# A change to a kernel

A Trainium2 kernel in raw Bass. Each change is traced through the code before it is run; then its result is given, and at the end why.

## The inputs

From the reference program:

~~~python
D_MODEL = 1024
BATCH = 1
SEQ = 256
DEPTH = 2
N_EVEN = (DEPTH + 1) // 2
N_ODD = DEPTH // 2
A_WIDTH = D_MODEL // 2
A_GROUP = 128
A_GROUPS = A_WIDTH // A_GROUP
A_CHUNK = 128
LN_EPS = 1e-5
B_WIDTH = D_MODEL // 2
B_HEAD = 64
B_HEADS = B_WIDTH // B_HEAD
LORA_W = 64
LORA_A = 64
LORA_G = 128
GN_EPS = 64e-5
SHIFT_W = 3 * B_WIDTH + LORA_W + LORA_A + LORA_G
EVEN_IN = 2 * A_WIDTH + SHIFT_W
C_HEAD = 64
C_HEADS = D_MODEL // C_HEAD
C_PATTERNS = ((128, 1), (512, 4), (2048, 16))
Q_BLOCK = 128
NEG_INF = -1e30
D_FF = 2816
CONV_WIDTH = 3
RMS_EPS = 1e-6
N_EVEN_2 = (DEPTH + 1) // 2
N_ODD_2 = DEPTH // 2
N_SUB = 3
FFN_RES = 0.5
D_FF_2 = ((8 * D_MODEL // 3 + 127) // 128) * 128
POOL_WINDOWS = (2, 4, 8, 16)
POOL_GROUPS = len(POOL_WINDOWS)
POOL_DIM = D_MODEL // 2
POOL_GROUP_DIM = POOL_DIM // POOL_GROUPS
D_SSM = D_MODEL
SSD_HEADDIM = 64
SSD_HEADS = D_SSM // SSD_HEADDIM
SSD_GROUPS = 2
D_STATE = 128
CONV_K = 4
CONV_DIM = D_SSM + 2 * SSD_GROUPS * D_STATE
def setup_inputs(seed=0):
    out = dict(first_inputs(seed))
    for name, value in second_inputs(seed + 1).items():
        if name != "x":
            out[name + "_2"] = value
    for name, value in third_inputs(seed + 2).items():
        if name != "x":
            out[name + "_3"] = value
    return out
def setup_inputs(seed=0):
    import zlib
    import numpy as np
    out = dict(_drawn_inputs(seed))
    spreads = {}
    factors = {'ev_ln_g': 5.213,
     'ev_ln_b': 4.75,
     'ev_b_s': 3.521,
     'ev_w2': 6.523,
     'ev_a0': 2.914,
     'ev_k_k': 8.0,
     'ev_k_a': 6.025,
     'ev_gn_g': 6.441,
     'ev_gn_b': 5.47,
     'od_norm': 8.0,
     'pool_scale_2': 5.388,
     'ssd_conv_b_2': 6.823,
     'ssd_d_2': 6.97,
     'ssd_norm_g_2': 3.486,
     'mla_q_norm_g_2': 8.0,
     'mla_kv_norm_g_2': 7.605,
     'gla_out_norm_3': 3.205,
     'conv_b_3': 4.033}
    for name, (base, spread) in spreads.items():
        noise = np.random.default_rng([zlib.crc32(name.encode()), seed]).standard_normal(out[name].shape)
        drawn = base * np.exp(spread * noise) if base else spread * noise
        out[name] = jnp.asarray(drawn.astype(out[name].dtype))
    for name, factor in factors.items():
        out[name] = (out[name] * factor).astype(out[name].dtype)
    return out
~~~

## The kernel

This version passes the check below. Parts that the changes do not touch are left out, as marked.

~~~python
from contextlib import ExitStack
import numpy as np
import concourse.bass as bass
from concourse import mybir
F32 = mybir.dt.float32
F32R = mybir.dt.float32r
I32 = mybir.dt.int32
ALU = mybir.AluOpType
ACT = mybir.ActivationFunctionType
P = 128
T = 256
NCH = T // P
D = 1024
KD = D // P
DFF = 2816
KF = DFF // P
TILES = 16
UNIT = TILES * P
SLOTS = 3
HALF_E = float(np.exp(-0.5))
# ... lines 21 to 27 left out
STAGES = ['ev', 'ffn0', 'dil', 'ffn1', 'fin1', 'ffn2', 'ssd', 'ffn3', 'ffn4', 'mla', 'ffn5', 'fin2', 'gla', 'ffn6', 'fin3']
BASE = {}
UNITS = 0
for _n, _k, _c in STREAM:
    BASE[_n] = UNITS
# ... lines 33 to 50 left out
CCOL = {}
# ... lines 52 to 56 left out
EPS_COL = {1e-6: 0, 1e-5: 1, 64e-5: 2}
# ... lines 58 to 75 left out
    bias = np.where(many > 0, np.log(np.maximum(many, 1)) * 8.0, -1e30)
    out["dil"] = np.concatenate([bias[:P, :P], bias[P:]], 1)
    bias = np.where(d >= 0, 0.0, -1e30)
# ... lines 79 to 88 left out
    out["ssd"] = np.concatenate([np.tile(cnt, (P, 1)), sel.reshape(P, -1)], 1)
# ... lines 90 to 109 left out
def three_blocks(nc, dram, out, counts):
    S = Steps(counts)
    stack = ExitStack()
    with stack:
        def sb(name, shape, dt=F32):
            return stack.enter_context(nc.sbuf_tensor(name, shape, dt))
        def sem(name):
            return stack.enter_context(nc.semaphore(name))
        ring = sb("ring", [P, SLOTS, UNIT])
        w_hi = sb("w_hi", [P, SLOTS, UNIT], F32R)
        w_lo = sb("w_lo", [P, SLOTS, UNIT], F32R)
        x = sb("x", [P, KD, T])
        hf = sb("hf", [P, KD, T])
        root = sb("root", [P, 3])
        rtok = sb("rtok", [P, 2])
        rms = sb("rms", [P, T])
        rstd = sb("rstd", [P, T])
        vec = sb("vec", [P, NVEC])
        const = sb("const", [P, NCONST])
        mod = sb("mod", [P, 144])
        modg = sb("modg", [P, 48])
# ... lines 131 to 133 left out
        with ExitStack() as over:
            zs = over.enter_context(nc.sbuf_tensor("zs", [P, 2, 2, T], F32))
            acc = over.enter_context(nc.sbuf_tensor("acc", [P, 2, 2, T], F32))
            sil = over.enter_context(nc.sbuf_tensor("sil", [P, 2, T], F32))
            gf = over.enter_context(nc.sbuf_tensor("gf", [P, 2, T], F32))
            g_hi = over.enter_context(nc.sbuf_tensor("g_hi", [P, KF, T], F32R))
            g_lo = over.enter_context(nc.sbuf_tensor("g_lo", [P, KF, T], F32R))
        with ExitStack() as over:
            over.enter_context(nc.sbuf_tensor("below", [P, mixed_size - 8 * T], F32))
            e_hi = over.enter_context(nc.sbuf_tensor("e_hi", [P, 4, T], F32R))
            e_lo = over.enter_context(nc.sbuf_tensor("e_lo", [P, 4, T], F32R))
        with ExitStack() as over:
            p_hi = over.enter_context(nc.sbuf_tensor("p_hi", [P, KD, T], F32R))
            over.enter_context(nc.sbuf_tensor("below_a", [P, T], F32))
            a_hi = over.enter_context(nc.sbuf_tensor("a_hi", [P, 4, T], F32R))
# ... lines 149 to 157 stand in the diff
        lo_ready = [sem(f"lo_ready{i}") for i in range(SLOTS)]
        z_free = sem("z_free")
        taps_done, silu_done, g_done = sem("taps_done"), sem("silu_done"), sem("g_done")
        ghi_done, glo_done = sem("ghi_done"), sem("glo_done")
# ... lines 162 to 167 left out
        def after(name):
            return steps[name.split(":")[0]], S.at(name)
        def step(name):
            S.mark(name)
            return steps[name.split(":")[0]], 1
# ... lines 173 to 176 left out
        def V(name, j=0, n=1):
            return vec[:, VCOL[name] + j:VCOL[name] + j + n]
# ... lines 179 to 182 left out
        def carve(off, *shape):
            n = int(np.prod(shape))
            assert off + n <= mixed_size, (off, shape)
            v = mix[:, off:off + n]
            if len(shape) == 1:
                return v
            names = "abcde"[:len(shape)]
            return v.rearrange(f"p ({' '.join(names)}) -> p {' '.join(names)}", **dict(zip(names[1:], shape[1:])))
        ones, ident, blk64, tri = C("ones"), C("ident"), C("blk64"), C("tri", 256)
        eps_at = {e: const[:, CCOL["eps"] + j:CCOL["eps"] + j + 1] for e, j in EPS_COL.items()}
# ... lines 193 to 202 left out
        def hi(act, n, i=0):
            if not isinstance(i, int) or n < UNITS:
                act.wait_ge(w_full[n % SLOTS], 16 * (n // SLOTS + 1) + i * 16)
                if n >= SLOTS:
                    act.wait_ge(unit_done, n - SLOTS + 1 + i * 3)
                act.activation(w_hi[:, n % SLOTS], ring[:, n % SLOTS], ACT.Copy).then_inc(hi_ready, 1)
        def lo(dve, n, i=0):
            if not isinstance(i, int) or n < UNITS:
                dve.wait_ge(hi_ready, n + 1 + i * 3)
                dve.tensor_tensor(w_lo[:, n % SLOTS], ring[:, n % SLOTS], w_hi[:, n % SLOTS],
                                  ALU.subtract).then_inc(lo_ready[n % SLOTS], 1)
# ... lines 214 to 221 left out
        def product(pe, o, w, a_hi, a_lo, first, last, **kw):
            pe.matmul(o, w[0], a_hi, start=first, stop=False, **kw)
            pe.matmul(o, w[0], a_lo, start=False, stop=False, **kw)
            return pe.matmul(o, w[1], a_hi, start=False, stop=last, **kw)
        def a_unit(pe, n, bank, i=0, blocks=2, ks=KD, parts=None):
            pe.wait_ge(lo_ready[n % SLOTS], n // SLOTS + 1 + i)
            s = n % SLOTS
            if parts:
# ... lines 230 to 236 left out
                for k in range(ks):
                    if k % 2 == 0:
                        pe.wait_ge(*after(f"dve:{parts}.lo{k // 2}"))
                    for b in range(2):
                        c, o = (2 * k + b) * P, ps[bank][:, b * T:(b + 1) * T]
                        done = pe.matmul(o, w_hi[:, s, c:c + P], h_lo[:, k], start=False, stop=b == 1 and k == ks - 1,
                                         skip_group_check=True)
# ... lines 244 to 263 left out
        def b_unit(pe, n, i, a_hi, a_lo, first, last, tag=None, far=False, banks=(2, 3, 4, 5)):
# ... lines 265 to 270 left out
            for kk, b in tiles:
                c = (8 * kk + b) * P
                done = product(pe, down_block(b, far, banks), (w_hi[:, s, c:c + P], w_lo[:, s, c:c + P]), a_hi(kk), a_lo(kk),
                               first and kk == 0 and (b % 2 == 0 or far and b == 7), last and kk == 1 and b % 2 == 1,
                               skip_group_check=True)
                if tag and kk == 1 and b in ((1, 3, 5, 6) if far else (1, 3, 5)):
                    done.then_inc(*step(f"pe:{tag}.b{b // 2}"))
            done.then_inc(unit_done, 1)
        def norm_act(act, tag, src, kb, size, eps, ready, shift=None, dst=0, split=True, between=None):
            norm_act_squares(act, tag, src, kb, eps, ready, dst)
            if between:
                between()
            norm_act_root(act, tag, size, eps)
            if split:
                norm_act_parts(act, tag, kb, shift, dst)
        def square_tiles(tag, kb):
            return [(0, 2), (2, 2), (4, 2), (6, 1), (7, 1)] if tag in STAGES else [(k, 2) for k in range(0, kb, 2)]
        def norm_act_squares(act, tag, src, kb, eps, ready, dst=0):
            for q, (k, n) in enumerate(square_tiles(tag, kb)):
                for w in ready(q):
                    act.wait_ge(*w)
# ... lines 292 to 297 stand in the diff
                           bias=eps_at[eps]).then_inc(*step(f"act:{tag}.rms"))
        def norm_act_parts(act, tag, kb, shift=None, dst=0):
            for k in range(kb):
                act.wait_ge(*after(f"dve:{tag}.h{k}"))
                src, dest = hf[:, dst + k], h_hi[:, dst + k]
                done = act.activation(dest, src, ACT.Copy) if shift is None else \
                    act.activation(dest, src, ACT.Identity, bias=shift(k))
                done.then_inc(*step(f"act:{tag}.hi{k}"))
        def norm_banks(tag):
            return (3, 5) if tag == "mla.kv" else (0, 7) if tag in STAGES else (6, 7)
        def norm_pool(pool, tag):
            for q in range(3):
                pool.wait_ge(*after(f"act:{tag}.sq{q}"))
                pool.tensor_tensor(hf[:, 2 * q], hf[:, 2 * q], hf[:, 2 * q + 1],
                                   ALU.add).then_inc(*step(f"pool:{tag}.pair{q}"))
# ... lines 313 to 315 left out
        def norm_pe(pe, tag, kb, dst=0):
            if tag not in STAGES:
                norm_pe_sums(pe, tag, kb, dst)
                norm_pe_over(pe, tag)
                return
            sums = ps[norm_banks(tag)[0]]
            for k, w in ((0, "pool:{}.pair0"), (2, "pool:{}.pair1"), (6, "act:{}.sq3"), (7, "act:{}.sq4"), (4, "pool:{}.pair2")):
                pe.wait_ge(*after(w.format(tag)))
                for c in range(NCH):
                    done = pe.matmul(sums[:, c:c + 1], hf[:, k, c * P:(c + 1) * P], ones[:, 0:1],
                                     start=k == 0 and c == 0, stop=k == 4 and c == 1, skip_group_check=True)
                if k == 0:
                    keep_warm(pe, 1)
            done.then_inc(*step(f"pe:{tag}.ss"))
            keep_warm(pe, 1)
            norm_pe_over(pe, tag)
            keep_warm(pe, 2)
# ... lines 333 to 341 left out
        def norm_pe_over(pe, tag):
            over = norm_banks(tag)[1]
# ... lines 344 to 347 left out
            done.then_inc(*step(f"pe:{tag}.over"))
        def norm_dve(dve, tag, src, kb, gain, shift=None, dst=0, split=True, to=None):
            norm_dve_root(dve, tag)
            norm_dve_parts(dve, tag, src, kb, gain, shift, dst, split, to)
        def norm_dve_root(dve, tag):
            dve.wait_ge(*after(f"act:{tag}.rms"))
            dve.reciprocal(rtok[:], root[:, 0:2]).then_inc(*step(f"dve:{tag}.rstd"))
        def norm_dve_parts(dve, tag, src, kb, gain, shift=None, dst=0, split=True, to=None):
            dve.wait_ge(*after(f"pe:{tag}.over"))
            rstd_over = ps[norm_banks(tag)[1]][:, 0:T]
            for k in range(kb):
                dve.scalar_tensor_tensor(out=hf[:, dst + k] if to is None else to[:, k], in0=src[:, k],
                                         scalar=gain(k), in1=rstd_over, op0=ALU.mult,
                                         op1=ALU.mult).then_inc(*step(f"dve:{tag}.h{k}"))
            for q in range(kb // 2 if split else 0):
                dve.wait_ge(*after(f"act:{tag}.hi{2 * q + 1}"))
                k = dst + 2 * q
                if shift is None:
                    done = dve.tensor_tensor(h_lo[:, k:k + 2], hf[:, k:k + 2], h_hi[:, k:k + 2], ALU.subtract)
                else:
                    for j in range(2):
# ... lines 369 to 378 stand in the diff
                    o = down_block(b, far)
                    if factor is None and n == 1:
                        done = dve.tensor_tensor(x[:, b], o, x[:, b], ALU.add)
                    elif factor is not None:
                        done = dve.scalar_tensor_tensor(out=x[:, b], in0=o, scalar=factor(b), in1=x[:, b],
                                                        op0=ALU.mult, op1=ALU.add)
                if factor is None and n == 2:
# ... lines 386 to 391 stand in the diff
            for l in range(count[name]):
                if waits[l]:
                    pe.wait_ge(*after(waits[l]))
                far = 2 * l >= KD
                end = l == count[name] - 1
                b_unit(pe, BASE[name] + l, 0, lambda kk: e_hi[:, 2 * l + kk - KD] if far else h_hi[:, (2 * l + kk + shift) % KD],
# ... lines 398 to 404 stand in the diff
                hi(act, BASE[name] + l + SLOTS)
        def b_stage_dve(dve, name, owed=0):
            for l in range(count[name] - owed):
# ... lines 408 to 421 left out
        def a_stage_pe(pe, name, parts, ch, by_token=0, half_last=False, ks=KD, before={}):
# ... lines 423 to 436 left out
        def a_stage_act(act, name, off, ch, tok=None, by_token=0, half_last=False, behind={}):
# ... lines 438 to 444 left out
            if half_last:
                n = b + ch - 1
                act.wait_ge(unit_done, n + 1)
                act.activation(mix[:, off + (ch - 1) * 512:off + (ch - 1) * 512 + T], ps[(n - b) % 3][:, 0:T],
                               ACT.Copy).then_inc(z_free, 1)
                hi(act, n + SLOTS)
            for l in range(ch, ch + by_token):
                act.wait_ge(unit_done, b + l + 1)
                act.activation(tok(l - ch), ps[l % 3][:].rearrange("p (c n) -> p c n", c=2),
                               ACT.Copy).then_inc(z_free, 1)
# ... lines 455 to 462 left out
                    behind[l]()
            dve.wait_ge(z_free, zbase[name] + count[name])
# ... lines 465 to 471 stand in the diff
            for b in range(2):
                done = dve.tensor_tensor_reduce(out=m_ring[:, j, b], in0=m_ring[:, j, b], in1=m_cs, scale=1.0, scalar=0.0,
                                                op0=ALU.mult, op1=ALU.add, accum_out=m_sum[:, 2 * j + b:2 * j + b + 1])
            done.then_inc(m_done, 1)
            if j == 1:
                dve.wait_ge(m_done, 2 * FFN_TURNS * f + 2 + i * 2)
                dve.tensor_tensor(mod[:, bass.ds(36 * f + i * 4, 4)], m_sum[:],
                                  vec[:, bass.ds(VCOL["mod_b_2"] + 36 * f + i * 4, 4)], ALU.add).then_inc(m_part, 1)
                dve.wait_ge(m_part, FFN_TURNS * f + 1 + i)
        def mod_gains(dve, l):
            for q in range(3):
                a, g = 72 * l + 24 * q, 24 * l + 8 * q
                dve.scalar_tensor_tensor(out=modg[:, g:g + 8], in0=mod[:, a + 8:a + 16], scalar=1.0,
                                         in1=V("norm_g_2", g, 8), op0=ALU.add, op1=ALU.mult)
# ... lines 486 to 491 stand in the diff
            up(2, b + 2, 0), up(3, b + 3, 0), down(0, b + 4, 0)
            turns = FFN_TURNS - 1
# ... lines 494 to 499 left out
        skew = nc.dram_tensor("bias_rows", (8, P, 384), F32, kind="Internal").ap()
        def ffn_pe(pe, name, parts):
# ... lines 502 to 513 stand in the diff
                       lambda kk: g_lo[:, 2 * j + kk] if isinstance(i, int) else g_lo[:, 2 * j + kk + 2 * i],
                       j == 0, j == 10, name if j == 10 else None, far=True)
            ffn_order(pe, name, up, down)
        def ffn_act(act, name):
            f = int(name[3:])
# ... lines 519 to 539 stand in the diff
                        hi(act, n + SLOTS, i)
                act.wait_ge(g_done, 22 * f + m + 1 + i * 2)
                dst = g_hi[:, m] if isinstance(i, int) else g_hi[:, m + 2 * i]
                act.activation(dst, gf[:, e], ACT.Copy).then_inc(ghi_done, 1)
                if m == KF - 1:
                    hi(act, n + SLOTS)
            def down(j, n, i):
                if j < 10:
                    hi(act, n + SLOTS, i)
                if j == 0 and name in ("ffn0", "ffn3"):
                    act.wait_ge(load_sem("c"), 16 if name == "ffn0" else 32)
                    act.activation(m_cs, m_cs, ACT.Silu).then_inc(*step(f"act:{name}.c"))
            ffn_order(act, name, up, down)
# ... lines 553 to 560 stand in the diff
                    dve.wait_ge(z_free, zbase[name] + m + 1 + i * 2)
                    for half in range(2):
                        dve.scalar_tensor_tensor(out=acc[:, e, half, 1:T], in0=zs[:, e, half, 0:T - 1],
                                                 scalar=vat("fcw" + name[3:], 44 + 22 * half + m + i * 2),
                                                 in1=acc[:, e, half, 1:T], op0=ALU.mult,
                                                 op1=ALU.add).then_inc(taps_done, 1)
                    for half in range(2):
                        dve.wait_ge(taps_done, k + half + 1 + i * 8)
                        dve.scalar_tensor_tensor(out=acc[:, e, half, 2:T], in0=zs[:, e, half, 0:T - 2],
# ... lines 570 to 576 stand in the diff
                    dve.wait_ge(glo_done, 22 * f + m - 1 + i * 2)
# ... lines 578 to 586 stand in the diff
                    mod_dve(dve, MODS[name], m - KF + 2, FFN_TURNS - 1)
                if name in dve_alone:
                    dve.wait_ge(ghi_done, 22 * f + m + 1 + i * 2)
                    dst, src = (g_lo[:, m], g_hi[:, m]) if isinstance(i, int) else (g_lo[:, m + 2 * i], g_hi[:, m + 2 * i])
                    dve.tensor_tensor(dst, gf[:, e], src, ALU.subtract).then_inc(glo_done, 1)
            def down(j, n, i):
                if name in dve_alone and j < 9:
# ... lines 594 to 599 stand in the diff
        def ffn_pool(pool, name):
            f = int(name[3:])
            def up(m, n, i):
                pool.wait_ge(ghi_done, 22 * f + m + 1 + i * 2)
                dst, src = (g_lo[:, m], g_hi[:, m]) if isinstance(i, int) else (g_lo[:, m + 2 * i], g_hi[:, m + 2 * i])
                pool.tensor_tensor(dst, gf[:, m % 2], src, ALU.subtract).then_inc(glo_done, 1)
# ... lines 606 to 609 left out
        def ffn_pool_owed(pool, n):
            if n < UNITS:
                pool.wait_ge(lo_ready[(n - 1) % SLOTS], (n - 1) // SLOTS + 1)
# ... lines 613 to 1045 left out
        def ev_dve(dve):
# ... lines 1047 to 1124 left out
            for j in range(2):
# ... lines 1126 to 1131 left out
                if j == 0:
                    dve.wait_ge(*after("dve:ev.shift"))
                dve.tensor_tensor(ev_oc[:, s], ev_oc[:, s], ev_bonus[:, s], ALU.add).then_inc(*step(f"dve:ev.ob{j}"))
                dve.wait_ge(*after(f"dve:ev.ob{j}"))
                dve.tensor_tensor(ev_yb[:, s], ev_oc[:, s], ev_g[:, s], ALU.mult).then_inc(*step(f"dve:ev.yb{j}"))
            for j in range(2):
                dve.wait_ge(*after(f"act:ev.ybhi{j}"))
                dve.tensor_tensor(h_lo[:, 4 + 2 * j:6 + 2 * j], ev_yb[:, 2 * j:2 * j + 2], h_hi[:, 4 + 2 * j:6 + 2 * j],
                                  ALU.subtract).then_inc(*step(f"dve:ev.yblo{j}"))
        x_in, vec_in, const_in = load_sem("x"), load_sem("vec"), load_sem("const")
        ffn_last = {n: BASE[n] + 32 for n in order if n.startswith("ffn")}
        def shift_of(i, s):
            return lambda k: mod[:, 72 * i + 24 * s + k:72 * i + 24 * s + k + 1]
        def gain_of(i, s):
# ... lines 1146 to 1151 stand in the diff
            "dil": (lambda k: V("od_norm", k), None, None),
            "ffn1": (lambda k: V("ff_norm1", k), None, None),
# ... lines 1154 to 1165 left out
        last_unit = dict(ffn_last)
        for a, b in (("ev", "ev_out"), ("dil", "od_out"), ("ssd", "ab_out"), ("mla", "mla_o"), ("gla", "mix_out")):
            if b in BASE:
                last_unit[a] = BASE[b] + count[b] - 1
# ... lines 1170 to 1179 stand in the diff
            ev_pe(pe)
            b_stage_pe(pe, "ev_out", ["dve:ev.yalo", None, "dve:ev.yblo0", "dve:ev.yblo1"], "ev")
# ... lines 1182 to 1274 left out
                        done = dve.tensor_tensor_reduce(out=att_rows(a, h, c), in0=scores_of(a, h)[c], in1=a["bias"](h, c),
                                                        scale=1.0, scalar=-3e38, op0=ALU.add, op1=ALU.max,
                                                        accum_out=a["st"][:, 0, h, c:c + 1])
# ... lines 1278 to 1296 left out
                dve.tensor_tensor(a["to"][1][:, 2 * j:2 * j + 2], bank(6 + j % 2, 2, T), a["to"][0][:, 2 * j:2 * j + 2],
                                  ALU.subtract).then_inc(*step(f"dve:{t}.lo{j}"))
# ... lines 1299 to 1308 left out
        dil = {
            "tag": "dil.att", "heads": 16, "scale": 0.125,
            "terms": lambda h: [(head_rows(dl_q, h), head_rows(dl_k, h))],
            "v": lambda h, s: dl_v[:, s, 64 * h:64 * h + 64],
            "bias": lambda h, c: dl_bias[:, 0:P] if c == 0 else dl_bias[:, P:3 * P],
            "pe_waits": [], "deep": 1, "to": (h_hi, h_lo), **att_places(6528),
# ... lines 1315 to 1327 left out
            dve.wait_ge(load_sem("dil"), 16)
# ... lines 1329 to 1341 left out
        mla = {
            "tag": "mla.att", "heads": 16, "scale": float(1 / np.sqrt(96)),
            "terms": lambda h: [(head_rows(ml_q, h), head_rows(ml_k, h)),
                                (ml_q[32 * (h % 4):32 * (h % 4) + 32, 8 + h // 4],
                                 ml_in[32 * (h % 4):32 * (h % 4) + 32, 8])],
            "v": lambda h, s: ml_v[:, s, 64 * h:64 * h + 64],
# ... lines 1348 to 1361 left out
            pe.wait_ge(load_sem("mla"), 32)
# ... lines 1363 to 1429 left out
            dve.wait_ge(load_sem("mla"), 32)
# ... lines 1431 to 1490 left out
            pool.wait_ge(load_sem("ssd"), 32)
# ... lines 1492 to 1580 left out
            pe.wait_ge(load_sem("ssd"), 32)
# ... lines 1582 to 1654 left out
            s = load_sem("ssd")
# ... lines 1656 to 1866 left out
                pe.wait_ge(load_sem("gla"), 48)
# ... lines 1868 to 1955 left out
            s = load_sem("gla")
# ... lines 1957 to 1961 left out
            act.dma_start(gl_bt, shifted).then_inc(load_sem("bias"), 16)
# ... lines 1963 to 2063 left out
            def scaled():
                dve.wait_ge(*after("dve:gla.gated"))
                for h in range(4):
                    if h % 2 == 0:
                        dve.wait_ge(*after(f"pe:gla.gover{h // 2}"))
                    s = slice(2 * h, 2 * h + 2)
                    dve.tensor_tensor(gl_r[:, s], gl_r[:, s], by_block(bank(6 + h // 2, 2, T)[:, h % 2], 2),
                                      ALU.mult).then_inc(*step(f"dve:gla.hn{h}"))
# ... lines 2072 to 2081 left out
                    dve.wait_ge(load_sem("bias"), 16)
# ... lines 2083 to 2110 left out
        with nc.Block() as block:
            @block.sync
            def _(sp):
# ... lines 2114 to 2132 left out
                for s, f in MODS.items():
# ... lines 2134 to 2144 left out
                    with sp.Fori(0, FFN_TURNS - 1, 1) as i:
                        for j in range(3):
                            n = b + 11 + j
                            sp.wait_ge(lo_ready[n % SLOTS], n // SLOTS + i)
# ... lines 2149 to 2161 left out
                sp.dma_start(out, src[:].rearrange("p k t -> p (k t)")).then_inc(stored, 16)
                sp.wait_ge(stored, 16)
            @block.tensor
# ... lines 2165 to 2171 stand in the diff
                        mixers["pe"][s](pe)
            @block.scalar
            def _(act):
# ... lines 2175 to 2182 stand in the diff
                    if s == "ev":
                        ev_act_loads(act)
# ... lines 2185 to 2189 left out
            def _(dve):
                dve.wait_ge(vec_in, 16)
# ... lines 2192 to 2202 stand in the diff
                    if s.startswith("ffn"):
                        ffn_dve(dve, s)
# ... lines 2205 to 2217 stand in the diff
                    if s.startswith("ffn"):
                        owed = last_unit[s] + 2
# ... lines 2220 to 2237 left out
def ffn_units(up, down):
    pairs = up.reshape(D, 2, KF, P).transpose(0, 2, 1, 3).reshape(D, 2 * DFF)
# ... lines 2240 to 2244 left out
def lay_out(a):
    at = {}
    def ev_in():
        w = a["ev_w_in"][0]
        u, v, r, k, val, lora = (w[:, c:d] for c, d in ((0, 512), (512, 1024), (1024, 1536), (1536, 2048), (2048, 2560),
# ... lines 2250 to 2349 left out
~~~

## The check

Each version is built for the chip and then run in the instruction-level simulator with its race detector on. The run must end, and the outputs must be finite and agree with the reference within bounds. A version can fail by a data race, a semaphore race, a deadlock, NaN or inf, wrong values, a read of memory that it has not written, or a refusal by the build. The simulator fills memory that was never written with NaN and refuses most reads of bytes that still belong to an earlier tile. The race detector takes semaphore waits and drains, with what follows from them, as order. Queue order serves between TensorE's matmuls and transposes, except in the row-tile case below; on another engine it does not order a compute instruction's write after an earlier compute instruction's read, whatever the distance. It also counts as data races, when nothing orders them, two engines on one PSUM bank and 32-partition quadrant, reads included; two matmuls from different row tiles of one tiling mode into one bank and quadrant; and two Pool instructions in which different Q7 cores both read or both write the same 16 partitions, the cores being counted from each operand's start partition. A wait on an engine's compute instruction covers its earlier compute instructions. Most reads of SBUF or PSUM bytes last written under another tensor's name are refused, padding included.

## Change 1, to the kernel above

~~~diff
--- before.py
+++ after.py
@@ -149,9 +149,14 @@
             a_lo = over.enter_context(nc.sbuf_tensor("a_lo", [P, 4, T], F32R))
             over.enter_context(nc.sbuf_tensor("below_p", [P, 10752 - 17 * T], F32))
             p_lo = over.enter_context(nc.sbuf_tensor("p_lo", [P, KD, T], F32R))
+        with ExitStack() as over:
+            over.enter_context(nc.sbuf_tensor("below_s", [P, 14336], F32))
+            s_hi = over.enter_context(nc.sbuf_tensor("s_hi", [P, KD, T + 2], F32R))
+            s_lo = over.enter_context(nc.sbuf_tensor("s_lo", [P, KD, T + 2], F32R))
         mix = sb("mix", [P, mixed_size])
         h_hi = sb("h_hi", [P, KD, T], F32R)
         h_lo = sb("h_lo", [P, KD, T], F32R)
+        fold = sb("fold", [P, 60])
         ps = [stack.enter_context(nc.psum_tensor(f"ps{i}", [P, 512], F32)) for i in range(8)]
         w_full = [sem(f"w_full{i}") for i in range(SLOTS)]
         hi_ready, unit_done = sem("hi_ready"), sem("unit_done")
@@ -292,6 +297,146 @@
                 act.activation(hf[:, dst + k:dst + k + n], src[:, k:k + n], ACT.Square).then_inc(*step(f"act:{tag}.sq{q}"))
                 if q == 0:
                     act.activation(root[:, 2:3], eps_at[eps], ACT.Sqrt)
+        LATE = ("ffn0", "ffn1", "ffn2", "ffn3", "ffn4", "ffn5", "ffn6")
+        FUSED = {"ffn2": "fin1"}
+        fin_gain = {"ffn2": "final_norm", "gla": "final_norm_g_2"}
+        at_fold = {"ffn2": 12, "gla": 36}
+        both = {t: fold[:, c:c + 8] for t, c in at_fold.items()}
+        gains_sq = {t: fold[:, c + 8:c + 24] for t, c in at_fold.items()}
+        shifted_at = {}
+        def late_columns(tag):
+            return T + 2 if shifted_at[tag] is not None else T
+        def late_out(tag, m, blk):
+            if shifted_at[tag] is not None:
+                return ps[2 + 2 * m + blk][:, 0:T + 2]
+            return ps[2 + m][:, blk * T:(blk + 1) * T]
+        def late_first(tag):
+            return BASE[tag]
+        def late_act_squares(act, tag, gain, ready):
+            if shifted_at[tag] is not None:
+                a = shifted_at[tag]
+                act.wait_ge(*after(f"dve:mod{a // 72}"))
+                act.activation(s_hi[:, :, T], mod[:, a:a + 8], ACT.Copy)
+                act.activation(s_hi[:, :, T + 1], mod[:, a:a + 8], ACT.Copy).then_inc(*step(f"act:{tag}.shift"))
+            for q, (k, n) in enumerate(square_tiles(tag, KD)):
+                act.wait_ge(*ready(q)[0])
+                for j in range(k, k + n):
+                    act.activation(s_hi[:, j, 0:T], x[:, j], ACT.Identity,
+                                   scale=gain(j)).then_inc(*step(f"act:{tag}.s{j}"))
+                act.activation(hf[:, k:k + n], x[:, k:k + n], ACT.Square).then_inc(*step(f"act:{tag}.sq{q}"))
+                if q == 0:
+                    act.activation(root[:, 2:3], eps_at[1e-6], ACT.Sqrt)
+        def late_act(act, tag, gain, shift, ready):
+            b = late_first(tag)
+            late_act_squares(act, tag, gain, ready)
+            hi(act, b + 2)
+            if tag in FUSED:
+                act.wait_ge(*after(f"dve:{tag}.var"))
+                act.activation(root[:, 0:2], fold[:, 2:4], ACT.Sqrt, scale=1.0 / D).then_inc(*step(f"act:{tag}.rms"))
+                act.activation(fold[:, 4:6], late_sums(tag, 0), ACT.Sqrt, scale=1.0 / D,
+                               bias=eps_at[1e-6]).then_inc(*step(f"act:{tag}.rms1"))
+            else:
+                norm_act_root(act, tag, D, 1e-6)
+            hi(act, b + 3)
+            norm_act_parts(act, tag, KD, shift)
+            act.activation(rstd[:], ps[7][:, 0:T], ACT.Copy).then_inc(*step(f"act:{tag}.over"))
+            hi(act, b + 4)
+        def late_sums(tag, j):
+            return ps[0][:, 0:4].rearrange("p (c j) -> p j c", j=2)[:, j]
+        def late_pe(pe, tag):
+            b, cols, two_banks = late_first(tag), late_columns(tag), shifted_at[tag] is not None
+            s = b % SLOTS
+            pe.wait_ge(lo_ready[s], b // SLOTS + 1)
+            for k in range(KD):
+                pe.wait_ge(*after(f"act:{tag}.s{k}"))
+                for blk in range(2):
+                    c, o = (2 * k + blk) * P, late_out(tag, 0, blk)
+                    pe.matmul(o, w_hi[:, s, c:c + P], s_hi[:, k, 0:cols], start=k == 0 and (two_banks or blk == 0),
+                              stop=False, skip_group_check=True)
+                    pe.matmul(o, w_lo[:, s, c:c + P], s_hi[:, k, 0:cols], start=False, stop=False, skip_group_check=True)
+            for k in range(KD):
+                pe.wait_ge(*after(f"dve:{tag}.s{k}"))
+                for blk in range(2):
+                    c = (2 * k + blk) * P
+                    done = pe.matmul(late_out(tag, 0, blk), w_hi[:, s, c:c + P], s_lo[:, k, 0:cols], start=False,
+                                     stop=k == KD - 1 and (two_banks or blk == 1), skip_group_check=True)
+            done.then_inc(unit_done, 1)
+            if tag in FUSED:
+                for k in range(KD):
+                    if k % 2 == 0 or k == KD - 1:
+                        pe.wait_ge(*after(f"act:{tag}.sq{k // 2 + (k == KD - 1)}"))
+                    for c in range(NCH):
+                        done = pe.matmul(ps[0][:, 2 * c:2 * c + 2], hf[:, k, c * P:(c + 1) * P],
+                                         gains_sq[tag][:, 2 * k:2 * k + 2], start=k == 0 and c == 0,
+                                         stop=k == KD - 1 and c == 1, skip_group_check=True)
+            else:
+                for k, w in ((6, "act:{}.sq3"), (7, "act:{}.sq4"), (0, "pool:{}.sum")):
+                    pe.wait_ge(*after(w.format(tag)))
+                    for c in range(NCH):
+                        done = pe.matmul(ps[0][:, c:c + 1], hf[:, k, c * P:(c + 1) * P], ones[:, 0:1],
+                                         start=k == 6 and c == 0, stop=k == 0 and c == 1, skip_group_check=True)
+            done.then_inc(*step(f"pe:{tag}.ss"))
+            n, s = b + 1, (b + 1) % SLOTS
+            pe.wait_ge(lo_ready[s], n // SLOTS + 1)
+            for blk in range(2):
+                for k in range(KD):
+                    c = (2 * k + blk) * P
+                    done = product(pe, late_out(tag, 1, blk), (w_hi[:, s, c:c + P], w_lo[:, s, c:c + P]), s_hi[:, k, 0:cols],
+                                   s_lo[:, k, 0:cols], k == 0 and (two_banks or blk == 0),
+                                   k == KD - 1 and (two_banks or blk == 1), skip_group_check=True)
+                    if blk == 0 and k == 3:
+                        late_pe_over(pe, tag)
+            done.then_inc(unit_done, 1)
+        def late_pe_over(pe, tag):
+            pe.wait_ge(*after(f"dve:{tag}.rstd"))
+            for c in range(NCH):
+                done = pe.matmul(ps[7][:, c * P:(c + 1) * P], rtok[:, c:c + 1].broadcast_to([P, P]), ident,
+                                 start=c == 0, stop=c == 1 and tag not in FUSED, skip_group_check=True)
+            if tag in FUSED:
+                for c in range(NCH):
+                    done = pe.matmul(ps[7][:, T + c * P:T + (c + 1) * P], fold[:, 6 + c:7 + c].broadcast_to([P, P]), ident,
+                                     start=False, stop=c == 1, skip_group_check=True)
+            done.then_inc(*step(f"pe:{tag}.over"))
+        def late_dve_lows(dve, tag, gain, q):
+            k, n = square_tiles(tag, KD)[q]
+            if q == 0 and shifted_at[tag] is not None:
+                a = shifted_at[tag]
+                dve.wait_ge(*after(f"act:{tag}.shift"))
+                for col in (T, T + 1):
+                    dve.tensor_tensor(s_lo[:, :, col], mod[:, a:a + 8], s_hi[:, :, col], ALU.subtract)
+            for j in range(k, k + n):
+                dve.wait_ge(*after(f"act:{tag}.s{j}"))
+                dve.scalar_tensor_tensor(out=s_lo[:, j, 0:T], in0=x[:, j], scalar=gain(j), in1=s_hi[:, j, 0:T],
+                                         op0=ALU.mult, op1=ALU.subtract).then_inc(*step(f"dve:{tag}.s{j}"))
+        def late_dve(dve, tag, gain, shift):
+            b = late_first(tag)
+            lo(dve, b + 2)
+            if tag in FUSED:
+                dve.wait_ge(*after(f"pe:{tag}.ss"))
+                dve.tensor_scalar(fold[:, 0:2], late_sums(tag, 0), 1e-6, D * 1e-12, ALU.mult,
+                                  ALU.add).then_inc(*step(f"dve:{tag}.var1"))
+                dve.wait_ge(*after(f"dve:{tag}.var1"))
+                dve.tensor_tensor(fold[:, 2:4], late_sums(tag, 1), fold[:, 0:2], ALU.add).then_inc(*step(f"dve:{tag}.var"))
+                dve.wait_ge(*after(f"act:{tag}.rms1"))
+                dve.reciprocal(fold[:, 6:8], fold[:, 4:6])
+            norm_dve_root(dve, tag)
+            norm_dve_parts(dve, tag, x, KD, gain, shift)
+        def late_dve_rescale(dve, tag, j):
+            for k in (2 * j, 2 * j + 1):
+                done = dve.scalar_tensor_tensor(out=x[:, k], in0=x[:, k], scalar=V(fin_gain[tag], k), in1=ps[7][:, T:2 * T],
+                                                op0=ALU.mult, op1=ALU.mult)
+            if j == 3:
+                done.then_inc(*step(f"dve:{tag}.source"))
+        def late_pool(pool, tag):
+            b = late_first(tag)
+            if tag not in FUSED:
+                norm_pool(pool, tag)
+                pool.wait_ge(*after(f"pool:{tag}.pair1"))
+                pool.tensor_tensor(hf[:, 0], hf[:, 0], hf[:, 2], ALU.add).then_inc(*step(f"pool:{tag}.four"))
+                pool.wait_ge(*after(f"pool:{tag}.four"))
+                pool.tensor_tensor(hf[:, 0], hf[:, 0], hf[:, 4], ALU.add).then_inc(*step(f"pool:{tag}.sum"))
+            lo(pool, b + 3)
+            lo(pool, b + 4)
         def norm_act_root(act, tag, size, eps):
             act.wait_ge(*after(f"pe:{tag}.ss"))
             act.activation(root[:, 0:2], ps[norm_banks(tag)[0]][:, 0:2], ACT.Sqrt, scale=1.0 / size,
@@ -369,10 +514,12 @@
                         done = dve.scalar_tensor_tensor(out=h_lo[:, k + j], in0=hf[:, k + j], scalar=shift(k + j),
                                                         in1=h_hi[:, k + j], op0=ALU.add, op1=ALU.subtract)
                 done.then_inc(*step(f"dve:{tag}.lo{q}"))
-        def residual_dve(dve, tag, last_unit, factor=None, between=None):
+        def residual_dve(dve, tag, last_unit, factor=None, between=None, lows=None):
             for q, (k, n) in enumerate(square_tiles(tag, KD)):
                 if q == 1 and between is not None:
                     lo_half(dve, between, 0)
+                if q > 1 and lows is not None:
+                    lows(q - 2)
                 far = tag.startswith("ffn")
                 dve.wait_ge(*(after(f"pe:{tag}.b{q}") if q < 3 + far else (unit_done, last_unit + 1)))
                 for b in range(k, k + n):
@@ -386,6 +533,9 @@
                     done = dve.tensor_tensor(x[:, k:k + 2], ps[2 + q][:].rearrange("p (a b) -> p a b", a=2),
                                              x[:, k:k + 2], ALU.add)
                 done.then_inc(*step(f"dve:{tag}.res{q}"))
+            if lows is not None:
+                lows(3)
+                lows(4)
             if between is not None:
                 lo_half(dve, between, 1)
         def b_stage_pe(pe, name, waits, tag, shift=0):
@@ -398,7 +548,7 @@
                        lambda kk: e_lo[:, 2 * l + kk - KD] if far else h_lo[:, (2 * l + kk + shift) % KD],
                        l == 0, end, tag if end else None)
         def between_of(s):
-            n = last_unit[s] + (1 if s.startswith("ffn") else 2)
+            n = last_unit[s] + (1 if s.startswith("ffn") and not next_late(s) else 2)
             return n if n < UNITS else None
         def b_stage_act(act, name, owed=0):
             for l in range(count[name] - owed):
@@ -465,7 +615,7 @@
         MODS = {"ffn0": 0, "ffn1": 1, "ffn2": 2, "ffn3": 3}
         FFN_TURNS = 9
         m_ring = carve(14336, 2, 2, D)
-        m_cs = carve(18432, D)
+        m_cs = carve(18464, D)
         m_sum = sb("m_sum", [P, 4])
         def mod_dve(dve, f, j, i):
             dve.wait_ge(m_full[j], 16 * (FFN_TURNS * f + 1) + i * 16)
@@ -486,6 +636,14 @@
                 done = dve.tensor_scalar(modr[:, g:g + 8], mod[:, a + 16:a + 24], 1.0 if q == 1 else 0.5, None, ALU.mult)
             done.then_inc(*step(f"dve:mod{l}"))
             dve.wait_ge(*after(f"dve:mod{l}"))
+            if l == 0:
+                dve.tensor_tensor(both["ffn2"], V("final_norm", 0, 8), modg[:, 0:8], ALU.mult).then_inc(*step("dve:mod.both"))
+                dve.wait_ge(*after("dve:mod.both"))
+        def next_late(name):
+            i = STAGES.index(name) + 1
+            if STAGES[i] in FUSED.values():
+                i += 1
+            return STAGES[i] if STAGES[i] in LATE else None
         def ffn_order(eng, name, up, down):
             b = BASE[name]
             up(0, b, 0), up(1, b + 1, 0)
@@ -502,12 +660,14 @@
             f = int(name[3:])
             conv = name in conv_ffns
             def up(m, n, i):
-                if m >= 2:
+                if m < 2:
+                    return
+                if m >= 4:
                     if conv:
                         pe.wait_ge(z_free, zbase[name] + m - 1 + i * 2)
                     else:
                         pe.wait_ge(g_done, 22 * f + m - 1 + i * 2)
-                a_unit(pe, n, m % 2, i, parts=parts if m == 0 else None)
+                a_unit(pe, n, m % 2, i, parts=parts if m == 2 else None)
             def down(j, n, i):
                 pe.wait_ge(glo_done, 22 * f + 2 * j + 2 + i * 2)
                 b_unit(pe, n, i, lambda kk: g_hi[:, 2 * j + kk] if isinstance(i, int) else g_hi[:, 2 * j + kk + 2 * i],
@@ -519,21 +679,28 @@
             conv = name in conv_ffns
             def up(m, n, i):
                 e = m % 2
-                act.wait_ge(unit_done, n + 1 + i * 3)
+                if m < 2:
+                    act.wait_ge(*after(f"dve:{name}.z{m}"))
+                else:
+                    act.wait_ge(unit_done, n + 1 + i * 3)
                 if conv:
                     c = nconv[name]
                     if 22 * c + m >= 2:
                         act.wait_ge(taps_done, 4 * (22 * c + m - 1) + i * 8)
-                    act.activation(zs[:, e], ps[e][:].rearrange("p (a b) -> p a b", a=2), ACT.Copy)
+                    if m >= 2:
+                        act.activation(zs[:, e], ps[e][:].rearrange("p (a b) -> p a b", a=2), ACT.Copy)
                     for half in range(2):
-                        done = act.activation(acc[:, e, half], ps[e][:, half * T:(half + 1) * T], ACT.Identity,
+                        done = act.activation(acc[:, e, half], zs[:, e, half] if m < 2 else ps[e][:, half * T:(half + 1) * T],
+                                              ACT.Identity,
                                               scale=vat("fcw" + name[3:], 88 + 22 * half + m + i * 2),
                                               bias=vat("fcb" + name[3:], 22 * half + m + i * 2))
                     done.then_inc(z_free, 1)
-                    if m < KF - 1:
+                    if 2 <= m < KF - 1:
                         hi(act, n + SLOTS, i)
                     act.wait_ge(taps_done, 4 * (22 * c + m + 1) + i * 8)
                     act.activation(sil[:, e], acc[:, e, 0], ACT.Silu).then_inc(silu_done, 1)
+                elif m < 2:
+                    act.activation(sil[:, e], sil[:, e], ACT.Silu, bias=fold[:, 8 + 2 * m:9 + 2 * m]).then_inc(silu_done, 1)
                 else:
                     act.activation(sil[:, e], ps[e][:, 0:T], ACT.Silu).then_inc(silu_done, 1)
                     if m < KF - 1:
@@ -553,8 +720,27 @@
         def ffn_dve(dve, name):
             f = int(name[3:])
             conv = name in conv_ffns
+            def scaled(m):
+                dve.wait_ge(unit_done, BASE[name] + m + 1)
+                over = rstd[:]
+                dve.wait_ge(*after(f"act:{name}.over"))
+                if conv:
+                    for half in range(2):
+                        done = dve.tensor_tensor(zs[:, m, half], late_out(name, m, half), over, ALU.mult)
+                    done.then_inc(*step(f"dve:{name}.z{m}"))
+                    return
+                if 22 * f + m >= 2:
+                    dve.wait_ge(glo_done, 22 * f + m - 1)
+                for half in range(2):
+                    dve.tensor_scalar(fold[:, 8 + 2 * m + half:9 + 2 * m + half], late_out(name, m, half)[:, T:T + 1], 1.0, None,
+                                      ALU.mult)
+                dve.tensor_tensor(sil[:, m], late_out(name, m, 0)[:, 0:T], over, ALU.mult).then_inc(*step(f"dve:{name}.z{m}"))
+                dve.tensor_tensor(gf[:, m], late_out(name, m, 1)[:, 0:T], over, ALU.mult).then_inc(*step(f"dve:{name}.v{m}"))
             def up(m, n, i):
                 e = m % 2
+                if m == 0:
+                    scaled(0)
+                    scaled(1)
                 if conv:
                     c = nconv[name]
                     k = 4 * (22 * c + m)
@@ -570,7 +756,7 @@
                                                  scalar=vat("fcw" + name[3:], 22 * half + m + i * 2),
                                                  in1=acc[:, e, half, 2:T], op0=ALU.mult,
                                                  op1=ALU.add).then_inc(taps_done, 1)
-                if m % 2 == 0:
+                if m % 2 == 0 and m >= 2:
                     lo(dve, n + SLOTS, i)
                 dve.wait_ge(silu_done, 22 * f + m + 1 + i * 2)
                 if 22 * f + m >= 2:
@@ -578,9 +764,16 @@
                 if conv:
                     dve.wait_ge(taps_done, k + 4 + i * 8)
                 val = acc[:, e, 1] if conv else ps[e][:, T:2 * T]
-                dve.tensor_tensor(gf[:, e], val, sil[:, e], ALU.mult).then_inc(g_done, 1)
-                if m % 2 == 1 and m < KF - 1:
+                if m < 2 and not conv:
+                    dve.wait_ge(*after(f"dve:{name}.v{m}"))
+                    dve.scalar_tensor_tensor(out=gf[:, e], in0=gf[:, e], scalar=fold[:, 9 + 2 * m:10 + 2 * m], in1=sil[:, e],
+                                             op0=ALU.add, op1=ALU.mult).then_inc(g_done, 1)
+                else:
+                    dve.tensor_tensor(gf[:, e], val, sil[:, e], ALU.mult).then_inc(g_done, 1)
+                if m % 2 == 1 and 2 <= m < KF - 1:
                     lo(dve, n + SLOTS, i)
+                if name in FUSED and m in (2, 3, KF - 2, KF - 1) and isinstance(i, int):
+                    late_dve_rescale(dve, name, m - 2 if m < 4 else m - KF + 4)
                 if name in MODS and not isinstance(i, int):
                     mod_dve(dve, MODS[name], m - 4, i)
                 elif name in MODS and m >= KF - 2:
@@ -594,6 +787,8 @@
                     lo(dve, n + SLOTS, i)
                 if j == 0 and name in ("ffn0", "ffn3"):
                     dve.wait_ge(*after(f"act:{name}.c"))
+                if j == 10 and next_late(name):
+                    lo(dve, n + 1)
                 if j == 10 and name in ("ffn1", "ffn3"):
                     mod_gains(dve, MODS[name] // 2)
             ffn_order(dve, name, up, down)
@@ -1146,6 +1341,9 @@
             return lambda k: modg[:, 24 * i + 8 * s + k:24 * i + 8 * s + k + 1]
         def factor_of(i, s):
             return lambda b: modr[:, 24 * i + 8 * s + b:24 * i + 8 * s + b + 1]
+        shifted_at.update({"ffn2": 0, "ssd": 24, "ffn3": 48, "ffn4": 72, "mla": 96, "ffn5": 120})
+        for n in ("ffn0", "dil", "ffn1", "gla", "ffn6"):
+            shifted_at[n] = None
         norm_of = {
             "ev": (lambda k: V("ev_norm", k), None, None),
             "ffn0": (lambda k: V("ff_norm0", k), None, None),
@@ -1170,10 +1368,14 @@
         mixers = {
             "pe": {}, "act": {}, "dve": {}, "pool": {},
         }
+        def gain_at(s):
+            return (lambda k: both[s][:, k:k + 1]) if s in FUSED else norm_of[s][0]
         def source_ready(i):
             if i == 0:
                 return lambda q: [(x_in, 16), (vec_in, 16), (const_in, 16)]
             p = STAGES[i - 1]
+            if p in FUSED.values():
+                p = STAGES[i - 2]
             return lambda q: [after(f"dve:{p}.h{(1, 3, 5, 6, 7)[q]}") if p.startswith("fin") else after(f"dve:{p}.res{q}")]
         def ev_all_pe(pe):
             ev_pe_early(pe)
@@ -2165,7 +2367,12 @@
             def _(pe):
                 pe.wait_ge(const_in, 16)
                 for i, s in enumerate(STAGES):
-                    norm_pe(pe, s, KD)
+                    if s in FUSED.values():
+                        continue
+                    if s in LATE:
+                        late_pe(pe, s)
+                    else:
+                        norm_pe(pe, s, KD)
                     if s.startswith("ffn"):
                         ffn_pe(pe, s, s)
                     elif s in mixers["pe"]:
@@ -2175,8 +2382,14 @@
                 act.wait_ge(const_in, 16)
                 owed = None
                 for i, s in enumerate(STAGES):
-                    norm_act(act, s, x, KD, D, 1e-6, source_ready(i), shift=norm_of[s][1],
-                             split=not s.startswith("fin"), between=(lambda: hi(act, 0)) if i == 0 else None)
+                    if s in FUSED.values():
+                        continue
+                    if s in LATE:
+                        late_act(act, s, gain_at(s), norm_of[s][1], source_ready(i))
+                        owed = None
+                    else:
+                        norm_act(act, s, x, KD, D, 1e-6, source_ready(i), shift=norm_of[s][1],
+                                 split=not s.startswith("fin"), between=(lambda: hi(act, 0)) if i == 0 else None)
                     for n in ([1, 2] if i == 0 else [owed] if owed else []):
                         hi(act, n)
                     owed = None if s.startswith("fin") else last_unit[s] + SLOTS
@@ -2192,11 +2405,22 @@
                 dve.tensor_scalar(omu[:], V("ev_mu", 0, 14), -1.0, 1.0, ALU.mult, ALU.add)
                 dve.tensor_scalar(omka[:], V("ev_k_a", 0, 4), -1.0, 1.0, ALU.mult,
                                   ALU.add).then_inc(*step("dve:ev.omu"))
+                dve.tensor_tensor(both["gla"], V("final_norm_g_2", 0, 8), V("norm_mix_3", 0, 8), ALU.mult)
+                for t, g in fin_gain.items():
+                    pairs = gains_sq[t].rearrange("p (k j) -> p j k", j=2)
+                    dve.tensor_tensor(pairs[:, 0], ones[:, 0:8], ones[:, 0:8], ALU.mult)
+                    dve.tensor_tensor(pairs[:, 1], V(g, 0, 8), V(g, 0, 8), ALU.mult)
                 owed = None
                 lo(dve, 0)
                 for i, s in enumerate(STAGES):
-                    norm_dve(dve, s, x, KD, norm_of[s][0], shift=norm_of[s][1], split=not s.startswith("fin"),
-                             to=x if s.startswith("fin") and s != "fin3" else None)
+                    if s in FUSED.values():
+                        continue
+                    if s in LATE:
+                        late_dve(dve, s, gain_at(s), norm_of[s][1])
+                        owed = None
+                    else:
+                        norm_dve(dve, s, x, KD, norm_of[s][0], shift=norm_of[s][1], split=not s.startswith("fin"),
+                                 to=x if s.startswith("fin") and s != "fin3" else None)
                     for n in ([1, 2] if i == 0 else [owed] if owed else []):
                         lo(dve, n)
                     owed = None if s.startswith("fin") else last_unit[s] + SLOTS
@@ -2205,13 +2429,21 @@
                     elif s in mixers["dve"]:
                         mixers["dve"][s](dve)
                     if not s.startswith("fin"):
-                        residual_dve(dve, s, last_unit[s], norm_of[s][2], between_of(s))
+                        t = next_late(s)
+                        residual_dve(dve, s, last_unit[s], norm_of[s][2], between_of(s),
+                                     (lambda q, t=t: late_dve_lows(dve, t, gain_at(t), q)) if t else None)
             @block.gpsimd
             def _(pool):
                 pool.wait_ge(const_in, 16)
                 owed = None
                 for s in STAGES:
-                    norm_pool(pool, s)
+                    if s in FUSED.values():
+                        continue
+                    if s in LATE:
+                        late_pool(pool, s)
+                        owed = None
+                    else:
+                        norm_pool(pool, s)
                     if owed and not s.startswith("fin"):
                         ffn_pool_owed(pool, owed)
                         owed = None
~~~

### Trace

1. Hunks, in order.
- Places: `s_hi`, `s_lo` `[P, 8, 258]` aliased at column 14336 of the mixed area; `fold` `[P, 60]` added.
- `late_*` helpers: scaled products of raw `x` for up units 0 and 1, into `ps[2..5]`; sums in `ps[0]`; spread rstd in `ps[7]`.
- `residual_dve`: gains `lows`, run from q = 2 onward.
- `between_of`: +2 instead of +1 for an ffn followed by a late stage.
- `m_cs`: 18432 to 18464.
- `mod_gains`: writes `both["ffn2"]`; `next_late` is added.
- `ffn_pe`: skips m < 2, and its bank wait starts at m = 4.
- `ffn_act`, `ffn_dve`: units 0 and 1 read scaled copies; low parts are handed out differently.
- `shifted_at`, `gain_at`, `source_ready`; four engine loops skip `fin1` and call the late routines.

2. Weight units. With b = BASE of an ffn, up 0..3 are b..b+3, down j is b+4+3j, and down 10 is b+32. High parts: `hi(act, n + SLOTS, i)` now starts at m = 2 (b+5); b+2, b+3, b+4 come from `late_act`; down 9 and up 21 give b+34 and b+33. None is missing.
Low parts for a late successor: b+33 by `lo(dve, n + 1)` at j = 10, b+34 by `between_of`, then the next stage's b+2 by `late_dve` and b+3, b+4 by the pool. Each once.
One `lo_ready` slot is raised by two engines, DVE for b and Pool for b+3. The second needs `hi` of b+3, which waits `unit_done` past unit b, which PE runs only after waiting on that slot's count. The increments are ordered.

3. Pool sum: `pair1` is waited before `hf[:, 0] += hf[:, 2]`; that covers `pair0`. The wait on `four` covers `pair2`, issued before it. PE then reads k = 6, 7 after `sq3`, `sq4`, and k = 0 after `pool:sum`. `start=k == 6` opens the bank. The sum is complete.

4. `fold`: columns 0..7 temporaries, 8..11 shift products, 12..35 for ffn2, 36..59 for gla. No overlap, ends at 60. `gains_sq` is written by DVE at its start and read by PE after `dve:ffn2.s{k}`, a later DVE instruction, which covers it. `both["ffn2"]` is written in ffn1's down 10, before ffn1's residual; ACT reads it after `dve:ffn1.res0`. Closed.

5. Does up 2, now in `ps[0]` without a `z_free` wait, collide with readers of the sums? `a_unit` has `parts=parts if m == 2`, and its printed low-part loop waits `dve:{parts}.lo`; those follow `act:{tag}.hi`, which ACT issues after the root read. The first lines of that branch are left out. For m = 4, `z_free >= zbase + 3` means m = 2 was evacuated, so the shifted bound is right.

6. The aliased columns. `s_hi` spans 14336 to 16400 and `s_lo` 16400 to 18464; `m_ring` is `carve(14336, 2, 2, D)`, to 18432. The DMA that fills `m_ring`, its waits and `mixed_size` are left out, so nothing follows about that overlap or about the assert for `m_cs` up to 19488.

7. Now the PSUM banks of the late products. For an unshifted tag, `ps[2 + m]` holds both blocks: unit 0 uses only `ps[2]`. For a shifted tag, `ps[2 + 2 * m + blk]`: unit 0 uses `ps[2]` and `ps[3]`, unit 1 uses `ps[4]` and `ps[5]`. Which banks is the previous residual still reading when unit 0 begins?

8. Take ffn0 after ev (`shifted_at` None). `late_pe` at k = 0 waits `act:ffn0.s0`. ACT issues it after `ready(0)[0]`, which is `dve:ev.res0`. Residual q = 0 reads `ps[2 + q]` = `ps[2]`. PE then writes only `ps[2]`. Ordered. Unit 1, in `ps[3]`, comes after `act:s7`, hence after res4. Good.

9. Take ffn2 (`shifted_at` 0) after ffn1. ffn1's factor is None (`"ff_norm1", k), None, None`), so the q = 1 read is printed: `done = dve.tensor_tensor(x[:, k:k + 2], ps[2 + q][:]...` with q = 1, which is `ps[3]`, signalled as `dve:ffn1.res1`.
PE side: `pe.wait_ge(lo_ready[s], b // SLOTS + 1)`, then k = 0: `pe.wait_ge(*after(f"act:{tag}.s{k}"))`, then blk 0 into `ps[2]` and blk 1 into `late_out(tag, 0, 1)` = `ps[3]`, with `start` true because `two_banks` is true.

10. Does any of these waits reach past res1?
- `act:ffn2.s0`: ACT waits `dve:mod0` for the shift columns, then `ready(0)[0]`. `source_ready` steps over `fin1` to `STAGES[i - 2]` = ffn1, so it is `dve:ffn1.res0`. res1 is a later DVE instruction, and a wait covers only earlier ones.
- `lo_ready` for unit b: raised by `lo(dve, n + 1)` in ffn1's down 10, before the residual.
- `dve:mod0`: raised in `mod_gains`, also before the residual.
- PE's own order follows its down products only, not the DVE reads of them.
None covers res1. The first wait that does is `act:s2`, at k = 2, after `ps[3]` has been written for k = 0 and 1.

11. Can timing hide it? Between res0 and res1 the DVE runs `lo_half(dve, between, 0)`, half of a 2048-column subtract, while ACT needs one 256-column activation to raise s0. So PE probably reaches `ps[3]` first, and with `start` it overwrites ffn1's blocks 2 and 3 before they are added to `x`. Even otherwise nothing orders the pair. The Trainium skill's PSUM page says two engines on one bank and quadrant at once is a collision that semaphores must prevent, reads included.

12. Other shifted tags repeat the form: ffn3, ffn4 and ffn5 also put blk 1 in `ps[3]` after res0 alone. Their predecessors' bank map, `down_block`, is left out, so ffn2 is the certain case.

13. Later parts, briefly. `rstd` takes `ps[7]` on ACT after `norm_act_parts`, whose `dve:h` waits cover `pe:over`. `late_dve_rescale` reads `ps[7][:, T:2T]` after the `act:over` wait in `scaled`. Both are ordered.

14. Weighing: the unit books balance and the unshifted stages are ordered. In ffn2, PE's write of `ps[3]` at k = 0, blk 1 has no order against DVE's residual read of `ps[3]`. Wrong values would follow too, but the detector should report the race first. The forecast is a data race on a PSUM bank.

Verdict before the run: it fails with a data race (chance of passing: 6 in 100).

### Result

The version failed with a data race.

~~~text
PsumBankConflict: PSUM bank conflict (core 0): PE WRITE(ps3) and the earlier DVE READ(ps3) both use PSUM bank 3, partitions 0-31, and nothing orders them: the earlier instruction is DVE instruction #900 and engine PE is only synchronized with DVE instructions through #898.
Prior Instruction I-15553 : DVE TensorTensor wait:S[pe_steps]>=137 out=[dt.float32@x_set+512:[[2048, 128], [1, 512]]] in=[dt.float32@ps3_set:[[512, 128], [1, 512]], dt.float32@x_set+512:[[2048, 128], [1, 512]]] op=AluOpType.add  update:S[dve_steps]++1
Current Instruction I-4314 :  PE Matmult out=[dt.float32@ps3_set:[[512, 128], [1, 258]]] in=[dt.float32r@s_hi_set:[[2064, 128], [1, 258]], dt.float32r@w_hi_set+2176:[[6144, 128], [1, 128]]] start_tensor_calc=True stop_tensor_calc=False tile_size=(128, 128) tile_position=(0, 0) 
~~~

## Trying a fix

Steps 9 and 10 found it: I-4314 is `ffn2`'s `k` = 0, `blk` = 1 matmul, 258 columns wide, into `ps3`. I-15553, DVE #900, is the `res1` read writing `x_set+512`. PE's knowledge stops at #898. Waiting for `s2` there serves every shifted tag.

~~~diff
--- before.py
+++ after.py
@@ -352,4 +352,6 @@
                 for blk in range(2):
                     c, o = (2 * k + blk) * P, late_out(tag, 0, blk)
+                    if two_banks and k == 0 and blk == 1:
+                        pe.wait_ge(*after(f"act:{tag}.s2"))
                     pe.matmul(o, w_hi[:, s, c:c + P], s_hi[:, k, 0:cols], start=k == 0 and (two_banks or blk == 0),
                               stop=False, skip_group_check=True)
~~~

`act:{tag}.s2` follows ACT's wait for the predecessor's `res1`, so the first `ps[3]` write now follows its last reader. Nothing that raises `s2` waits for unit 0 of the late stage, so no deadlock arises, and no count changes. The remaining risk is a hidden fault in `ffn3` to `ffn5`, above all where `s_lo` may share columns with `e_hi` and `e_lo` in the mixed area, whose size is not printed. Chance of passing: 62 in 100.

The patched version passed the check.

The pass confirms that `s2` orders the first `ps[3]` write behind the residual's read; the patched version was not run on a chip. The patch cures the fault. In the late stages that use two banks it gives up some overlap: the k = 0, blk 1 product and all PE work behind it also wait for ACT's first squares and its `s2` copy. The passing run showed no fault where `s_lo` may share columns with `e_hi` and `e_lo`, a doubt resting on left-out lines.

## Why change 1 failed

The deciding rule stands in the stated check and in the Trainium skill's PSUM page: the accesses of two engines to one bank and quadrant must be ordered, reads included. The earlier kernel was protected twice: `a_unit(pe, n, m % 2, ...)` sent units 0 and 1 to banks 0 and 1, and `norm_pe` waited for `sq3` and `sq4`, which follow the residual's reads. A run on a chip could go wrong: the page describes `PSUM_COLLISION` and wrong read data, and `start=True` overwrites sums not yet added to `x`. Not run on a chip.

The trace in hindsight. Steps 9 and 10 decided it: `s0` reaches back only to `res0`, while blk 1 needs `res1`.

One false step. Step 11: "overwrites ffn1's blocks 2 and 3". The matmul writes 258 columns, so it overwrites block 2 (256) and only two columns of block 3.

Step 11's `lo_half` duration rests on left-out lines and is a guess about timing. Steps 5, 6 and 12 declare their left-out lines; step 2's "Each once" leans on left-out Pool lines too.

Step 12's doubt about the other shifted tags is not settled by the message, but the patched version has the same wait in every late stage that uses two banks. On step 6, its pass means that the assert for `m_cs` held and that the simulator found no fault in the aliased columns.

To carry over. When a change moves early products into PSUM banks that the previous stage's residual still drains, check for each bank which drain step the first write's waits actually cover, especially where a one-bank unit becomes a two-bank unit.
